# A change to a kernel

A Trainium2 kernel in Tile for eight cores. Each change is traced through the code before it is run; then its result is given, and at the end why.

## The inputs

From the reference program:

~~~python
D_MODEL = 1024
BATCH = 1
SEQ = 1024
DEPTH = 1
GRID_W = 64
CTX_LEN = 256
CHUNK = 128
Q_BLOCK = 128
EPS = 1e-6
ROPE_THETA = 10000.0
N_MOD = 6
A_HEADS = 4
A_HEAD_DIM = 64
A_WIDTH = A_HEADS * A_HEAD_DIM
ATT_Q_HEADS = 8
ATT_KV_HEADS = 2
ATT_HEAD_DIM = 64
ATT_REP = ATT_Q_HEADS // ATT_KV_HEADS
ATT_WIDTH = ATT_Q_HEADS * ATT_HEAD_DIM
ATT_KV_WIDTH = ATT_KV_HEADS * ATT_HEAD_DIM
ATT_SCALE = ATT_HEAD_DIM ** -0.5
ROPE_AXIS_DIM = ATT_HEAD_DIM // 2
ROPE_AXIS_FREQS = ROPE_AXIS_DIM // 2
C_WIDTH = 256
D_MIX = A_WIDTH + ATT_WIDTH + C_WIDTH
D_FF = 2816
OFF_AU = 0
OFF_AV = OFF_AU + A_WIDTH
OFF_Q = OFF_AV + A_WIDTH
OFF_K = OFF_Q + ATT_WIDTH
OFF_V = OFF_K + ATT_KV_WIDTH
OFF_CB = OFF_V + ATT_KV_WIDTH
OFF_CC = OFF_CB + C_WIDTH
OFF_CH = OFF_CC + C_WIDTH
D_IN = OFF_CH + C_WIDTH
kernel_name = "hybrid_parallel_heads_diffusion_trunk"
_first_inputs = setup_float32
~~~

The reference program's inputs, by name, type and shape, before any split over the cores:

~~~text
x: bfloat16 [1, 1024, 1024]
c: bfloat16 [1, 1024]
ctx: bfloat16 [1, 256, 1024]
c_ctx: bfloat16 [1024]
w_mod: bfloat16 [1, 1024, 6144]
b_mod: bfloat16 [1, 6144]
norm1_g: bfloat16 [1, 1024]
w_in: bfloat16 [1, 1024, 2048]
q_norm_g: bfloat16 [1, 64]
k_norm_g: bfloat16 [1, 64]
gmlp_w: bfloat16 [1, 4, 128, 128]
gmlp_b: bfloat16 [1, 4, 128]
conv_c_w: bfloat16 [1, 3, 256]
w_out: bfloat16 [1, 1024, 1024]
norm2_g: bfloat16 [1, 1024]
ffn_up: bfloat16 [1, 1024, 5632]
ffn_conv_w: bfloat16 [1, 3, 5632]
ffn_down: bfloat16 [1, 2816, 1024]
final_g: bfloat16 [1024]
~~~

## The kernel

This version passes the check below. Parts that the changes do not touch are left out, as marked.

~~~python
import numpy as np
import ml_dtypes
from contextlib import ExitStack
from concourse import mybir, bass
from concourse.libnrt import PhysicalAddress, get_dma_mask_from_physical, logical_to_physical_core_id
BF = mybir.dt.bfloat16
F32 = mybir.dt.float32
ALU = mybir.AluOpType
AF = mybir.ActivationFunctionType
AX = mybir.AxisListType
PSUM = bass.MemoryType.PSUM
G8 = [list(range(8))]
EPS = 1e-6
DEPTH = 3
def input_shard_spec():
    return {}
def _tables():
    t = np.arange(1024)
    row, col = (t // 64).astype(np.float64), (t % 64).astype(np.float64)
    inv = 10000.0 ** (-2.0 * np.arange(16) / 32.0)
    ang = np.stack([row[:, None] * inv, col[:, None] * inv], axis=1)
    c, s = np.cos(ang), np.sin(ang)
    cf = np.stack([c, c], axis=2).reshape(1024, 64)
    sf = np.stack([-s, s], axis=2).reshape(1024, 64)
    return np.concatenate([cf, sf], axis=1).astype(np.float32)
def _masks():
    m = np.zeros((8, 18), np.float32)
    for r in range(8):
        if r > 0:
            m[r, r - 1] = 1.0
            m[r, 16] = 1.0
        if r < 7:
            m[r, 8 + r + 1] = 1.0
            m[r, 17] = 1.0
    return m
def kernel(tc, ins, outs):
# ... lines 37 to 39 left out
    rope_d = nc.inline_tensor(_tables(), name="rope_tab")
# ... lines 41 to 57 left out
    SYNC = mybir.DependencyInfo(mybir.DependencyClass.Sync, mybir.DependencyReason.DATA)
    def after(a, b):
        tc.add_manual_dep(a.ins, b.ins.name, SYNC, reason="order")
    es = ExitStack()
    with es:
        es.enter_context(tc.manual_schedule())
        wp = es.enter_context(tc.sbuf_pool(name="wp", bufs=1))
        cp = es.enter_context(tc.sbuf_pool(name="cp", bufs=1))
        er_cm = tc.sbuf_pool(name="er", bufs=1)
        er = er_cm.__enter__()
        ps1 = tc.tile_pool(name="ps1", bufs=1, space=PSUM)
        p1 = ps1.__enter__()
        win = wp.tile([128, 8, 2048], BF, name="win", offset=0)
        wm1 = wp.tile([128, 8, 256], BF, name="wm1", offset=32768)
        wm2 = wp.tile([128, 8, 512], BF, name="wm2", offset=36864)
        wout = wp.tile([128, 8, 1024], BF, name="wout", offset=45056)
        cx = [wp.tile([128, 1024], BF, name=f"cx{t}", offset=135168 + 2048 * t) for t in range(2)]
        cv = er.tile([128, 2, 8], BF, name="cv")
        xt = cp.tile([128, 1024], BF, name="xt")
        ident = cp.tile([128, 128], BF, name="ident")
        stream = []
        def wload(dst, src, hold=None):
            d = sp.dma_start(dst, src)
            if len(stream) >= DEPTH:
                after(d, stream[-DEPTH])
            if hold is not None:
                after(d, hold)
            stream.append(d)
# ... lines 86 to 89 left out
        r1 = er.tile([10, 128], BF, name="r1")
# ... lines 91 to 97 left out
        qg = cp.tile([128, 2, 64], BF, name="qg")
        pool.dma_start(qg[:, 0, :], ins["q_norm_g"][0:1, :].partition_broadcast(128))
        pool.dma_start(qg[:, 1, :], ins["k_norm_g"][0:1, :].partition_broadcast(128))
        rope = er.tile([128, 128], F32, name="rope")
        pool.dma_start(rope[:], rope_d[bass.ds(pid * 128, 128), :])
        mk = cp.tile([128, 18], F32, name="mk")
        pool.dma_start(mk[:], mask_d[bass.ds(pid, 1), :].partition_broadcast(128))
        r2 = er.tile([18, 128], BF, name="r2")
# ... lines 106 to 108 left out
        ones = cp.tile([128, 128], BF, name="ones")
        dve.memset(ones[:], 1.0)
        wz = cp.tile([128, 512], BF, name="wz")
        dve.memset(wz[:], 0.0)
        epsb = cp.tile([128, 1], F32, name="epsb")
        dve.memset(epsb[:], EPS)
        wps = p1.tile([128, 512], F32, name="wps")
        def warm(n, rhs=None):
            for _ in range(n):
                pe.matmul(wps[:], lhsT=ones[:], rhs=wz[:] if rhs is None else rhs, start=True, stop=True)
        def rsq(dst, src):
            act.activation(dst, src, AF.Ln, bias=epsb[0:src.shape[0], :])
            return act.activation(dst, dst, AF.Exp, scale=-0.5)
        th = er.tile([128, 2, 8], F32, name="th")
        dve.tensor_scalar(th[:], cv[:], -1.0, 80.0, ALU.mult, ALU.min)
        ssq = cp.tile([128, 4], F32, name="ssq")
        rs = cp.tile([128, 4], F32, name="rs")
        junk = cp.tile([128, 1024], BF, name="junk")
        sc = cp.tile([128, 2, 8], BF, name="sc")
# ... lines 128 to 136 left out
        r1t = cp.tile([128, 10], F32, name="r1t")
        g1n, bm1 = r1t[:, 0:8], r1t[:, 8:10]
        xn = wp.tile([128, 1024], BF, name="xn", offset=129536)
        cxn = [wp.tile([128, 1024], BF, name=f"cxn{t}", offset=139264 + 2048 * t) for t in range(2)]
        hT = er.tile([128, 8, 130], BF, name="hT")
        hcT = wp.tile([128, 8, 256], BF, name="hcT", offset=147456)
        xT = cp.tile([128, 8, 128], BF, name="xT")
        xnT = er.tile([128, 8, 128], BF, name="xnT")
        cxT = wp.tile([128, 8, 256], BF, name="cxT", offset=143360)
        def trans8(src, dsts, engs):
            for half in range(2):
                tp = p1.tile([128, 4, 128], BF, name="tp", tag="tp", bufs=4)
                for k in range(4):
                    kk = half * 4 + k
                    pe.transpose(tp[:, k, :], src[:, kk * 128:(kk + 1) * 128], ident[:])
                (act.copy if engs[half] else dve.tensor_copy)(dsts(half), tp[:])
        dve.tensor_scalar(cxn[0][:], cx[0][:], rs[:, 2:3], None, ALU.mult)
        r1p = p1.tile([128, 10], BF, name="r1p", tag="tp", bufs=4)
        pe.transpose(r1p[:], r1[:], ident[0:10, 0:10])
        dve.tensor_copy(r1t[:], r1p[:])
        gm = p1.tile([128, 2, 2], F32, name="gm", tag="pj", bufs=3)
# ... lines 158 to 160 left out
        m1 = cp.tile([128, 2, 2], F32, name="m1")
        M1 = cp.tile([128, 8, 2, 2], F32, name="M1")
        m1i = dve.tensor_tensor(m1[:], gm[:], bm1.unsqueeze(2).to_broadcast([128, 2, 2]), ALU.add)
        with tc.collective(replica_groups=G8, shared_outs=[M1[:]], sems=1) as cc:
            inc = cc.remote_dma_broadcast_einops(M1[:], m1[:], remote_sem=cc.sems[0], repeat="R p t v -> S p R t v")
            cc.wait_inc(cc.sems[0], inc, acquire=[M1[:]])
        dve.tensor_scalar(xn[:], xt[:], rs[:, 0:1], None, ALU.mult)
        warm(2)
        win_q = win[:, :, 512:1024]
        wload(cx[1][:], ctx_d[128:256, :], hold=m1i)
        for k in range(2):
            wload(win[:, k * 4:k * 4 + 4, 512:1024], win_v[:, k * 4:k * 4 + 4, 512:1024])
        wload(win[:, :, 256:512], win_v[:, :, 256:512])
        r3 = er.tile([44, 3, 128], BF, name="r3")
        pool.dma_start(r3[:], f_cw.rearrange("w (t p) -> t w p", p=128))
        trans8(xn, lambda h: xnT[:, h * 4:h * 4 + 4, :], (0, 0))
        cxp = []
        for half in range(2):
            tp = p1.tile([128, 4, 128], BF, name="tp", tag="tp", bufs=4)
            for k in range(4):
                kk = half * 4 + k
                pe.transpose(tp[:, k, :], cxn[0][:, kk * 128:(kk + 1) * 128], ident[:])
            cxp.append(tp)
        warm(1)
        M1v = M1[:].rearrange("p r t v -> p (r t) v")
        A1 = cp.tile([128, 8, 2], F32, name="A1")
        dve.scalar_tensor_tensor(A1[:], M1v[:, 8:16, :], 1.0, g1n.unsqueeze(2).to_broadcast([128, 8, 2]), ALU.add, ALU.mult)
        def modul(dst, src, k, v, on_act):
            if on_act:
                act.activation(dst, src, AF.Identity, scale=A1[:, k, v:v + 1], bias=M1v[:, k, v:v + 1])
            else:
                dve.tensor_scalar(dst, src, A1[:, k, v:v + 1], M1v[:, k, v:v + 1], ALU.mult, ALU.add)
        for k in range(8):
            modul(hT[:, k, 1:129], xnT[:, k, :], k, 0, k % 3 == 1)
        for half in range(2):
            act.copy(cxT[:, half * 4:half * 4 + 4, 0:128], cxp[half][:])
        rc = er.tile([128, 2, 2, 64], F32, name="rc")
        for i in (1, 0):
            s_ = 0.125 if i == 0 else 1.0
            dve.scalar_tensor_tensor(rc[:, i, 0, :], rope[:, 0:64], s_, qg[:, i, :], ALU.mult, ALU.mult)
            gsw = qg[:, i, :].rearrange("p (a h f) -> p a h f", a=2, h=2)
            osw = rc[:, i, 1, :].rearrange("p (a h f) -> p a h f", a=2, h=2)
            rsw = rope[:, 64:128].rearrange("p (a h f) -> p a h f", a=2, h=2)
            for hh in range(2):
                dve.scalar_tensor_tensor(osw[:, :, hh, :], rsw[:, :, hh, :], s_, gsw[:, :, 1 - hh, :], ALU.mult, ALU.mult)
        act.activation(junk[:], cx[1][:], AF.Square, scale=1.0 / 32, accum_out=ssq[:, 3:4])
        kv = p1.tile([128, 256], F32, name="kv", tag="pj", bufs=3)
        for k in range(8):
            pe.matmul(kv[:], lhsT=hT[:, k, 1:129], rhs=win[:, k, 1024:1280], start=(k == 0), stop=(k == 7))
        kvs = cp.tile([128, 272], BF, name="kvs")
        KV = cp.tile([128, 8, 272], BF, name="KV")
        for e in range(2):
            pool.tensor_copy(kvs[:, 256 + 8 * e:264 + 8 * e], hT[:, :, 1 + 127 * e])
        def rope_pre(e, dst, src, b_, nh, i):
            av_ = dst.rearrange("p (h d) -> p h d", d=64)
            s3 = src.rearrange("p (h d) -> p h d", d=64)
            e.tensor_tensor(av_, s3, rc[:, i, 0, :].unsqueeze(1).to_broadcast([128, nh, 64]), ALU.mult)
            s5 = src.rearrange("p (h a t f) -> p h a t f", a=2, t=2, f=16)
            b5 = b_.rearrange("p (h a t f) -> p h a t f", a=2, t=2, f=16)
            r4 = rc[:, i, 1, :].rearrange("p (a t f) -> p a t f", a=2, t=2)
            for t in range(2):
                e.tensor_tensor(b5[:, :, :, t, :], s5[:, :, :, 1 - t, :],
                                r4[:, :, t, :].unsqueeze(1).to_broadcast([128, nh, 2, 16]), ALU.mult)
            return e.tensor_tensor(dst, dst, b_, ALU.add)
        s1 = er.tile([128, 16], F32, name="s1")
        kvf = er.tile([128, 256], F32, name="kvf")
        act.copy(kvf[:], kv[:])
        for g in range(2):
            act.activation(junk[:, g * 64:g * 64 + 64], kvf[:, g * 64:g * 64 + 64], AF.Square, scale=0.125, accum_out=s1[:, 12 + g:13 + g])
        pool.tensor_copy(kvs[:, 128:256], kvf[:, 128:256])
        xtp = []
        for half in range(2):
            tp = p1.tile([128, 4, 128], BF, name="tp", tag="tp", bufs=4)
            for k in range(4):
                kk = half * 4 + k
                pe.transpose(tp[:, k, :], xt[:, kk * 128:(kk + 1) * 128], ident[:])
            xtp.append(tp)
        kn = er.tile([128, 128], F32, name="kn")
        kr = er.tile([128, 128], BF, name="kr")
        rb = er.tile([128, 512], F32, name="rb")
        rope_pre(dve, kn[:], kvf[:, 0:128], rb[:, 0:128], 2, 1)
        rsq(s1[:, 12:14], s1[:, 12:14])
        rsq(rs[:, 3:4], ssq[:, 3:4])
        dve.tensor_tensor(kr[:].rearrange("p (h d) -> p h d", d=64), kn[:].rearrange("p (h d) -> p h d", d=64),
                          s1[:, 12:14].unsqueeze(2).to_broadcast([128, 2, 64]), ALU.mult)
        warm(4)
        rp = p1.tile([128, 150], BF, name="rp", tag="tp", bufs=4)
# ... lines 248 to 251 left out
        tk = p1.tile([128, 128], BF, name="tk", tag="tp", bufs=4)
        pe.transpose(tk[:], kr[:], ident[:])
        kvi = dve.tensor_copy(kvs[:, 0:128], tk[:])
        dve.tensor_scalar(cxn[1][:], cx[1][:], rs[:, 3:4], None, ALU.mult)
        with tc.collective(replica_groups=G8, shared_outs=[KV[:]], sems=1) as cc:
            inc = cc.remote_dma_broadcast_einops(KV[:], kvs[:], remote_sem=cc.sems[0], repeat="R p f -> S p R f")
            cc.wait_inc(cc.sems[0], inc, acquire=[KV[:]])
        gbr = cp.tile([4, 128], BF, name="gbr")
        pool.dma_start(gbr[:], ins["gmlp_b"][0])
        selt = cp.tile([4, 2, 128], BF, name="selt")
        pool.dma_start(selt[:], sel_d[:, :, :])
        for c in (0, 1536, 1792, 1280):
            wload(win[:, :, c:c + 256], win_v[:, :, c:c + 256], hold=kvi if c == 0 else None)
        wm2_v = w_mod[:, bass.ds(pid * 512 + 2048, 512)].rearrange("(p j) n -> p j n", p=128)
        for h in range(2):
# ... lines 267 to 273 left out
        def load_up(i, hold=None):
            t = wp.tile([128, 8, 2, 256], BF, name=f"wup{i}", offset=45056 + 16384 + i * 8192)
            for a in range(2):
                wload(t[:, :, a, :], up_v[:, :, a, i * 256:(i + 1) * 256], hold=hold if a == 0 else None)
            wup.append(t)
        def load_dn(i):
            t = wp.tile([128, 2, 1024], BF, name=f"wdn{i}", offset=i * 4096)
            wload(t[:], dn_v[:, 2 * i:2 * i + 2, :])
            wdn.append(t)
        def halo(dst, src, tmp, red):
            for s in range(2):
                dve.tensor_tensor(tmp[:, s, :, :], src(s), mk[:, s * 8:(s + 1) * 8].unsqueeze(1).to_broadcast([128, 8, 8]), ALU.mult)
            dve.tensor_reduce(red, tmp, AX.X, ALU.add)
            dve.tensor_copy(dst[:, :, 0], red[:, 0, :])
            dve.tensor_copy(dst[:, :, 129], red[:, 1, :])
        ht_ = cp.tile([128, 2, 8, 8], F32, name="ht_")
        hr_ = cp.tile([128, 2, 8], F32, name="hr_")
        qf = er.tile([128, 512], F32, name="qf")
        qn = wp.tile([128, 512], F32, name="qn", offset=133120)
        qr = er.tile([128, 512], BF, name="qr")
        sq = er.tile([128, 512], F32, name="sq")
        qp = p1.tile([128, 512], F32, name="qp", tag="pj", bufs=3)
        def q_proj(ks):
            for k in ks:
                pe.matmul(qp[:].rearrange("p (j g d) -> p j g d", g=2, d=64), lhsT=hT[:, k, 1:129],
                          rhs=win_q[:, k, :].rearrange("p (g j d) -> p j g d", g=2, d=64), start=(k == 0), stop=(k == 7))
        for half in range(2):
            act.copy(xT[:, half * 4:half * 4 + 4, :], xtp[half][:])
        r2t = cp.tile([128, 18], F32, name="r2t")
        act.copy(r2t[:], r2p)
        bm2, g2n = r2t[:, 0:4], r2t[:, 4:12]
        ccw = r2t[:, 12:18].rearrange("p (w t) -> p w t", w=3)
        fcwf = cp.tile([128, 3, 44], F32, name="fcwf")
        act.copy(fcwf[:], r3p)
        q_proj(range(4))
        trans8(cxn[1], lambda h: cxT[:, h * 4:h * 4 + 4, 128:256], (0, 1))
        q_proj(range(4, 8))
        modul(hcT[:, 5, :], cxT[:, 5, :], 5, 1, True)
        for k in (0, 1, 2, 3, 4, 6, 7):
            modul(hcT[:, k, :], cxT[:, k, :], k, 1, False)
        for h in range(2):
            act.copy(qf[:, h * 256:h * 256 + 256], qp[:, h * 256:h * 256 + 256])
        act.activation(sq[:], qf[:], AF.Square, scale=0.125)
        rope_pre(pool, qn[:, 0:256], qf[:, 0:256], rb[:, 0:256], 4, 0)
        rope_pre(pool, qn[:, 256:512], qf[:, 256:512], rb[:, 256:512], 4, 0)
        gw = er.tile([128, 4, 128], BF, name="gw")
        pool.dma_start(gw[:], ins["gmlp_w"][0].rearrange("h p q -> p h q"))
        kvc = [p1.tile([128, 256], F32, name=f"kvc{t}", tag="pj", bufs=3) for t in range(2)]
        for k in range(8):
            for t in range(2):
                pe.matmul(kvc[t][:], lhsT=hcT[:, k, t * 128:(t + 1) * 128], rhs=win[:, k, 1024:1280], start=(k == 0), stop=(k == 7))
        QT = [cp.tile([128, 2, 128], BF, name=f"QT{i}") for i in range(2)]
        def q_norm(e, h):
            e.tensor_tensor(qr[:, h * 256:h * 256 + 256].rearrange("p (h d) -> p h d", d=64),
                            qn[:, h * 256:h * 256 + 256].rearrange("p (h d) -> p h d", d=64),
                            s1[:, h * 4:h * 4 + 4].unsqueeze(2).to_broadcast([128, 4, 64]), ALU.mult)
        def q_trans(tq, h):
            for j in range(2):
                pe.transpose(tq[:, j, :], qr[:, h * 256 + j * 128:h * 256 + j * 128 + 128], ident[:])
        KcT = cp.tile([128, 256], BF, name="KcT")
        Vc = cp.tile([128, 2, 128], BF, name="Vc")
        kcb = er.tile([128, 2, 2, 64], BF, name="kcb")
        kg = er.tile([128, 4, 64], F32, name="kg")
        mixT = cp.tile([128, 8, 128], BF, name="mixT")
        wsT = cp.tile([128, 4, 128], BF, name="wsT")
        def projT(dsts, c0, n):
            for t, d in enumerate(dsts):
                if d is None:
                    continue
                for k in range(8):
                    pe.matmul(d, lhsT=win[:, k, c0 + t * 128:c0 + (t + 1) * 128],
                              rhs=hT[:, k, 0:130] if n == 130 else hT[:, k, 1:129], start=(k == 0), stop=(k == 7))
        gg = er.tile([128, 512], F32, name="gg")
        sqc = er.tile([128, 4, 64], F32, name="sqc")
        dve.tensor_reduce(s1[:, 0:8], sq[:].rearrange("p (h d) -> p h d", d=64), AX.X, ALU.add)
        for t in range(2):
            act.activation(sqc[:, 2 * t:2 * t + 2, :], kvc[t][:, 0:128].rearrange("p (h d) -> p h d", d=64), AF.Square, scale=0.125)
        for t in range(2):
            act.copy(Vc[:, t, :], kvc[t][:, 128:256])
        rsq(s1[:, 0:8], s1[:, 0:8])
        dve.tensor_reduce(s1[:, 8:12], sqc[:], AX.X, ALU.add)
        for t in range(2):
            dve.tensor_tensor(kg[:, 2 * t:2 * t + 2, :], kvc[t][:, 0:128].rearrange("p (h d) -> p h d", d=64),
                              qg[:, 1, :].unsqueeze(1).to_broadcast([128, 2, 64]), ALU.mult)
        halo(hT[:], lambda s: KV[:, :, 264 - 8 * s:272 - 8 * s].rearrange("p r k -> p k r"), ht_[:], hr_[:])
        rsq(s1[:, 8:12], s1[:, 8:12])
        act.preload_act_table_set("gelu_apprx_tanh_and_others")
        avu = p1.tile([128, 512], F32, name="avu", tag="pj", bufs=3)
        for k in range(8):
            pe.matmul(avu[:, 0:256], lhsT=hT[:, k, 1:129], rhs=win[:, k, 256:512], start=(k == 0), stop=(k == 7))
        projT([avu[:, 256:384]], 0, 128)
        q_norm(dve, 0)
        q_norm(pool, 1)
        tk2 = p1.tile([128, 2, 128], BF, name="tk2", tag="tp", bufs=4)
        tq0 = p1.tile([128, 2, 128], BF, name="tq", tag="tp", bufs=4)
        q_trans(tq0, 0)
        dve.tensor_tensor(kcb[:].rearrange("p t g d -> p (t g) d"), kg[:], s1[:, 8:12].unsqueeze(2).to_broadcast([128, 4, 64]), ALU.mult)
        dve.tensor_copy(QT[0][:], tq0[:])
        projT([None, avu[:, 384:512]], 0, 128)
        for t in range(2):
            pe.transpose(tk2[:, t, :], kcb[:, t, :, :], ident[:])
        dve.tensor_copy(KcT[:], tk2[:].rearrange("p t n -> p (t n)"))
        act.activation(gg[:], avu[:], AF.Gelu_apprx_tanh)
        act.preload_act_table_set("natural_log_exp_and_others")
        cbs = cp.tile([128, 2, 128], F32, name="cbs")
        m2 = cp.tile([128, 4], F32, name="m2")
        M2 = cp.tile([128, 8, 4], F32, name="M2")
        M2v = M2[:].rearrange("p r t -> p (r t)")
        G1 = M2v[:, 0:8]
        B2 = M2v[:, 8:16]
        A2 = cp.tile([128, 8], F32, name="A2")
        g2r = xt[:].rearrange("p (f n) -> p f n", f=8)
        ps1.__exit__(None, None, None)
        for i in range(5):
            load_up(i)
            load_dn(i)
        ps2 = tc.tile_pool(name="ps2", bufs=1, space=PSUM, reuse_waits="tile")
        p2 = ps2.__enter__()
        SS = [p2.tile([128, 1536], F32, name=f"S{i}", offset=6144 * i) for i in range(2)]
        TT = [p2.tile([128, 512], F32, name=f"T{i}", offset=12288 + 2048 * i) for i in range(2)]
        Sb = [SS[i][:, 0:1280] for i in range(2)]
        pt0 = TT[0][:, 0:256].bitcast(BF).rearrange("p (t n) -> p t n", n=128)
        pt1 = TT[1][:, 0:384].bitcast(BF).rearrange("p (t n) -> p t n", n=128)
        Oa = TT[0][:, 256:512].rearrange("p (j g d) -> p j g d", g=2, d=64)
        Op = [Oa[:, j % 2, :, :] for j in range(4)]
        Pb = [wp.tile([128, 1280], BF, name=f"P{i}", offset=126976 + i * 2560) for i in range(2)]
        PTb = [wp.tile([128, 10, 128], BF, name=f"PT{i}", offset=135168 + i * 2560) for i in range(2)]
        sums = cp.tile([128, 8], F32, name="sums")
        nmx = cp.tile([128, 8], F32, name="nmx")
        rin = cp.tile([128, 8], F32, name="rin")
        Ob = cp.tile([128, 8, 64], BF, name="Ob")
        def scores(n):
            j, g = n // 2, n % 2
            pr = slice(g * 64, g * 64 + 64)
            S = Sb[n % 2]
            q_ = QT[j // 2][pr, j % 2, :]
            for r in range(2):
                pe.matmul(S[:, r * 512:(r + 1) * 512], lhsT=q_, rhs=KV[pr, r * 4:(r + 1) * 4, 0:128], start=True, stop=True)
            pe.matmul(S[:, 1024:1280], lhsT=q_, rhs=KcT[pr, :], start=True, stop=True)
        def rowmax(n):
            dve.tensor_reduce(nmx[:, n:n + 1], Sb[n % 2], AX.X, ALU.max, negate=True)
        def expo(n):
            act.activation(Pb[n % 2][:], Sb[n % 2], AF.Exp, bias=nmx[:, n:n + 1], accum_out=sums[:, n:n + 1])
        def transp(n):
            for t in range(10):
                pe.transpose(pt0[:, t, :] if t < 4 else pt1[:, t - 4, :], Pb[n % 2][:, t * 128:(t + 1) * 128], ident[:])
        def evac_a(n):
            act.copy(PTb[n % 2][:, 0:4, :], pt0)
        def evac_d(n):
            dve.tensor_copy(PTb[n % 2][:, 4:10, :], pt1)
        def pv(n):
            g = n % 2
            for t in range(10):
                rhs = KV[:, t, 128 + g * 64:192 + g * 64] if t < 8 else Vc[:, t - 8, g * 64:g * 64 + 64]
                pe.matmul(Op[n // 2][:, g, :], lhsT=PTb[n % 2][:, t, :], rhs=rhs, start=(t == 0), stop=(t == 9))
        Obv = Ob[:].rearrange("p (g j) d -> p j g d", g=2)
        def normo(j):
            dve.tensor_tensor(Obv[:, j:j + 2, :, :], Oa, rin[:, 2 * j:2 * j + 4].rearrange("p (j g) -> p j g", g=2).unsqueeze(3).to_broadcast([128, 2, 2, 64]), ALU.mult)
        mo = [None] * 8
        def mo_part(f, ks, first, last):
            for i, k in enumerate(ks):
                pe.matmul(mo[f][:, 0:128], lhsT=wout[:, k, f * 128:(f + 1) * 128], rhs=mixT[:, k, :],
                          start=(first and i == 0), stop=(last and i == len(ks) - 1))
        def o_trans(dst, hs):
            for i, t in enumerate(hs):
                pe.transpose(dst[:, i, :], Ob[:, 2 * t:2 * t + 2, :], ident[:])
        ug = gg[:, 256:512].rearrange("p (t n) -> p t n", t=2)
        vg = gg[:, 0:256].rearrange("p (h d) -> p h d", d=64)
        mu = cp.tile([128, 4], F32, name="mu")
        var = cp.tile([128, 4], F32, name="var")
        vsq = cp.tile([128, 4, 64], F32, name="vsq")
        vln = cp.tile([128, 4, 64], BF, name="vln")
        zz = cp.tile([128, 2, 130], F32, name="zz")
        ccs = cp.tile([128, 2, 130], F32, name="ccs")
        yy = cp.tile([128, 2, 128], F32, name="yy")
        y2 = vsq[:].rearrange("p h d -> p (h d)").rearrange("p (t n) -> p t n", t=2)
        def short_conv():
            for w in range(3):
                dst = yy[:] if w == 0 else y2
                pool.tensor_tensor(dst, zz[:, :, w:w + 128], ccw[:, w, :].unsqueeze(2).to_broadcast([128, 2, 128]), ALU.mult)
                if w:
                    pool.tensor_tensor(yy[:], yy[:], y2, ALU.add)
            pool.tensor_tensor(mixT[:, 6:8, :], cbs[:], yy[:], ALU.mult)
        scores(0)
        rowmax(0)
        scores(1)
        rowmax(1)
        expo(0)
        expo(1)
        slot = TT[1][:, 384:512]
        pcc = TT[0][:, 0:260].rearrange("p (t n) -> p t n", t=2)
        pch = TT[1][:, 0:260].rearrange("p (t n) -> p t n", t=2)
        tq1 = TT[0][:, 260:388].bitcast(BF).rearrange("p (t n) -> p t n", t=2)
        q_trans(tq1, 1)
        projT([pcc[:, t, :] for t in range(2)], 1536, 130)
        dve.tensor_copy(QT[1][:], tq1)
        dve.tensor_copy(ccs[:], pcc)
        projT([pch[:, t, :] for t in range(2)], 1792, 130)
        for _ in range(8):
            pe.matmul(TT[0][:, 388:512], lhsT=ones[:], rhs=wz[:, 0:124], start=True, stop=True)
        scores(2)
        dve.tensor_tensor(zz[:], pch, ccs[:], ALU.mult)
        rowmax(2)
        dve.tensor_reduce(mu[:], vg, AX.X, ALU.add)
        dve.tensor_scalar(mu[:], mu[:], 1.0 / 64, None, ALU.mult)
        pool.tensor_tensor(vg, vg, mu[:].unsqueeze(2).to_broadcast([128, 4, 64]), ALU.subtract)
        pool.tensor_tensor(vsq[:], vg, vg, ALU.mult)
        for n in range(8):
            if 0 < n < 6:
                scores(n + 2)
            if n > 0:
                pv(n - 1)
            transp(n)
            if n in (1, 2):
                projT([slot] if n == 1 else [None, slot], 1280, 128)
            elif n == 3:
                gm2 = TT[1][:, 384:388]
                for t in range(4):
                    for j in range(8):
                        pe.matmul(gm2[:, t:t + 1], lhsT=wm2[:, j, t * 128:(t + 1) * 128], rhs=sc[:, 0, j:j + 1], start=(j == 0), stop=(j == 7))
            elif n < 7:
                for _ in range((3, 0, 0, 0, 3, 4, 8)[n]):
                    pe.matmul(slot, lhsT=ones[:], rhs=wz[:, 0:128], start=True, stop=True)
            if 0 < n < 7:
                expo(n + 1)
            if 0 < n < 6:
                rowmax(n + 2)
            if n == 4:
                dve.reciprocal(rin[:, 0:4], sums[:, 0:4])
            evac_a(n)
            evac_d(n)
            if n == 7:
                dve.reciprocal(rin[:, 4:8], sums[:, 4:8])
            if n in (1, 2):
                dve.tensor_copy(cbs[:, n - 1, :], slot)
            if n == 3:
                dve.tensor_tensor(m2[:], gm2, bm2, ALU.add)
                with tc.collective(replica_groups=G8, shared_outs=[M2[:]], sems=1) as cc:
                    inc = cc.remote_dma_broadcast_einops(M2[:], m2[:], remote_sem=cc.sems[0], repeat="R p t -> S p R t")
                    cc.wait_inc(cc.sems[0], inc, acquire=[M2[:]])
            if n == 2:
                dve.tensor_reduce(var[:], vsq[:], AX.X, ALU.add)
                dve.tensor_scalar(var[:], var[:], 1.0 / 64, None, ALU.mult)
            if n == 3:
                rsq(var[:], var[:])
                pool.tensor_tensor(vln[:], vg, var[:].unsqueeze(2).to_broadcast([128, 4, 64]), ALU.mult)
                short_conv()
            if n == 4:
                normo(0)
            if n == 6:
                pool.tensor_copy(g2r, M2v[:, 24:32].unsqueeze(2).to_broadcast([128, 8, 128]))
                b2 = p2.tile([128, 512], F32, name="b2", offset=4096)
                to = b2[:, 0:128].bitcast(BF).rearrange("p (t n) -> p t n", t=2)
                mx = b2[:, 256:512].rearrange("p (t n) -> p t n", t=2)
                mo[1] = p2.tile([128, 512], F32, name="mo1", offset=2048)
                tw = mo[1][:, 256:512].bitcast(BF).rearrange("p (h n) -> p h n", h=4)
                o_trans(to, (0, 2))
                for h in range(4):
                    pe.transpose(tw[:, h, :], gw[:, h, :], ident[:])
                dve.tensor_copy(mixT[:, 2:5:2, :], to)
                act.copy(wsT[:], tw)
        for f in (0, 1, 3, 4, 5):
            if f != 1:
                mo[f] = p2.tile([128, 512], F32, name=f"mo{f}", offset=2048 * f)
            mo_part(f, (6, 7, 2, 4), True, False)
            if f == 0:
                for t in range(2):
                    for h in (2 * t, 2 * t + 1):
                        pe.matmul(mx[(h % 2) * 64:(h % 2) * 64 + 64, t, :], lhsT=vln[:, h, :], rhs=wsT[:, h, :], start=True, stop=False)
                    pe.matmul(mx[:, t, :], lhsT=selt[:, t, :], rhs=gbr[:], start=False, stop=True)
            if f == 1:
                pv(7)
        dve.tensor_tensor(mixT[:, 0:2, :], mx, ug, ALU.mult)
        normo(2)
        mo[2] = p2.tile([128, 512], F32, name="mo2", offset=4096)
        to2 = TT[1][:, 0:128].bitcast(BF).rearrange("p (t n) -> p t n", t=2)
        o_trans(to2, (1, 3))
        for f in (0, 1, 3, 4, 5):
            mo_part(f, (0, 1), False, False)
        mo_part(2, (6, 7, 2, 4, 0, 1), True, False)
        mo[6], mo[7] = mo[0], mo[1]
        dve.tensor_copy(mixT[:, 3:6:2, :], to2)
        dve.scalar_tensor_tensor(A2[:], M2v[:, 16:24], 1.0, g2n, ALU.add, ALU.mult)
        er_cm.__exit__(None, None, None)
        wk = es.enter_context(tc.sbuf_pool(name="wk", bufs=2, reuse_waits="tile"))
        lt = es.enter_context(tc.sbuf_pool(name="lt", bufs=1, reuse_waits="tile"))
        x1T = lt.tile([128, 8, 128], F32, name="x1T")
        x1b = KV[:].rearrange("p r f -> p (r f)")[:, 0:1024].rearrange("p (f n) -> p f n", f=8)
        sq2 = junk[:].rearrange("p (f n) -> p f n", f=8)
        u2 = lt.tile([128, 8, 128], F32, name="u2")
        msq = TT[0][:, 0:128]
        for f in range(8):
            mo_part(f, (3, 5) if f < 6 else (2, 3, 4, 5, 6, 7, 0, 1), f >= 6, True)
            dve.scalar_tensor_tensor(x1T[:, f, :], mo[f][:, 0:128], G1[:, f:f + 1], xT[:, f, :], ALU.mult, ALU.add)
            act.activation(sq2[:, f, :], x1T[:, f, :], AF.Square, scale=1.0 / 32)
            pool.tensor_copy(x1b[:, f, :], x1T[:, f, :])
        for f in range(8):
            pe.matmul(msq, lhsT=ones[:], rhs=sq2[:, f, :], start=(f == 0), stop=(f == 7))
        rr = ccs[:, 0, 0:128]
        rri = rsq(rr, msq)
        g2p = []
        for h in range(2):
            g2p.append(p2.tile([128, 512], F32, name=f"g2p{h}", offset=2048 * (4 + h)))
            for t in range(4):
                pe.matmul(g2p[h][:, t * 128:(t + 1) * 128], lhsT=g2r[:, h * 4 + t, :], rhs=ident[:], start=True, stop=True)
        tx = TT[1][:].bitcast(BF).rearrange("p (f n) -> p f n", n=128)
        for f in range(8):
            pe.transpose(tx[:, f, :], x1b[:, f, :], ident[:])
        x1 = lt.tile([128, 1024], BF, name="x1")
        g2b = lt.tile([128, 1024], F32, name="g2b")
        h2T = lt.tile([128, 8, 130], BF, name="h2T")
        hb = lt.tile([128, 2, 8], BF, name="hb")
        hf = lt.tile([128, 2, 8], F32, name="hf")
        HB = lt.tile([128, 8, 2, 8], BF, name="HB")
        for e in range(2):
            c = 127 * e
            dve.scalar_tensor_tensor(hf[:, e, :], x1T[:, :, c], rr[:, c:c + 1], A2[:], ALU.mult, ALU.mult)
        hbi = dve.tensor_tensor(hb[:], hf[:], B2.unsqueeze(1).to_broadcast([128, 2, 8]), ALU.add)
        with tc.collective(replica_groups=G8, shared_outs=[HB[:]], sems=1) as cc:
            inc = cc.remote_dma_broadcast_einops(HB[:], hb[:], remote_sem=cc.sems[0], repeat="R p e k -> S p R e k")
            cc.wait_inc(cc.sems[0], inc, acquire=[HB[:]])
        for k in range(8):
            dve.scalar_tensor_tensor(u2[:, k, :], x1T[:, k, :], A2[:, k:k + 1], rr, ALU.mult, ALU.mult)
            if k % 4 == 3:
                dve.tensor_scalar(h2T[:, k, 1:129], u2[:, k, :], B2[:, k:k + 1], None, ALU.add)
            else:
                act.activation(h2T[:, k, 1:129], u2[:, k, :], AF.Identity, bias=B2[:, k:k + 1])
        fg = lt.tile([128, 1024], BF, name="fg")
# ... lines 602 to 607 left out
        ps4 = tc.tile_pool(name="ps4", bufs=1, space=PSUM, reuse_waits="tile")
        p4 = ps4.__enter__()
        us = [p4.tile([128, 130], F32, name=f"u{i}", offset=2048 * i) for i in range(6)]
        dn = [p4.tile([128, 512], F32, name=f"dn{i}", offset=12288 + 2048 * i) for i in range(2)]
        gts = [None] * 22
        YOn = [wp.tile([128, 1024], BF, name=f"YOn{r}", offset=45056 + 2048 * r) for r in range(1, 4)]
        YOb = [wp.tile([128, 4, 512], BF, name=f"YOb{i}", offset=45056 + 8192 + 4096 * i) for i in range(2)]
# ... lines 615 to 617 left out
        def down(i):
            for n in range(2):
                pe.matmul(dn[n][:], lhsT=gts[i][:], rhs=wdn[i // 2][:, i % 2, n * 512:(n + 1) * 512], start=(i == 0), stop=(i == 21))
        def up(i, a, cols):
            wt = wup[i // 2]
            c0 = (i % 2) * 128
            for k in range(8):
                pe.matmul(us[(2 * i + a) % 6][:, cols], lhsT=wt[:, k, a, c0:c0 + 128], rhs=h2T[:, k, cols], start=(k == 0), stop=(k == 7))
        def conv(i, a):
            u_ = us[(2 * i + a) % 6]
            ti = a * 22 + i
            t1 = wk.tile([128, 128], F32, name="t1", tag=f"t1{a}", bufs=2)
            act.activation(t1[:], u_[:, 1:129], AF.Copy, scale=fcwf[:, 1, ti:ti + 1])
            t2 = wk.tile([128, 128], F32, name="t2", tag=f"t2{a}", bufs=2)
            dve.scalar_tensor_tensor(t2[:], u_[:, 0:128], fcwf[:, 0, ti:ti + 1], t1[:], ALU.mult, ALU.add)
            t3 = wk.tile([128, 128], F32, name="t3", tag=f"t3{a}", bufs=2)
            dve.scalar_tensor_tensor(t3[:], u_[:, 2:130], fcwf[:, 2, ti:ti + 1], t2[:], ALU.mult, ALU.add)
            return t3
        def fin(i, cvd):
            sg = wk.tile([128, 128], F32, name="sg", tag="sg", bufs=2)
            act.activation(sg[:], cvd[1][:], AF.Silu)
            gt = wk.tile([128, 128], BF, name="gt", tag="gt", bufs=5)
            (dve if i == 21 else pool).tensor_tensor(gt[:], sg[:], cvd[0][:], ALU.mult)
            gts[i] = gt
# ... lines 642 to 676 left out
        x2 = wp.tile([128, 1024], F32, name="x2", offset=61440)
        xg = wp.tile([128, 1024], F32, name="xg", offset=61440 + 4096)
        fs = cp.tile([128, 4], F32, name="fs")
        fr = lt.tile([128, 1], F32, name="fr")
        yo = wp.tile([128, 1024], BF, name="yo", offset=61440 + 8192)
# ... lines 682 to 701 left out
                def phys(r):
                    return logical_to_physical_core_id(arm.logical - rank + r, arm.node_id_4, trn_type="TRN2")
# ... lines 704 to 723 left out
~~~

## The check

Each version is built for the chip and then run in the instruction-level simulator with its race detector on. The run must end, and the outputs must be finite and agree with the reference within bounds. A version can fail by a data race, a semaphore race, a deadlock, NaN or inf, wrong values, a read of memory that it has not written, or a refusal by the build. The simulator fills memory that was never written with NaN and refuses most reads of bytes that still belong to an earlier tile. Tile gives a tile its slot at its first write; tiles of one tag take their slots in the order in which the code first writes them, while other ready work may be reordered; a deadlock over slots is found when the kernel is built.

## Change 1, to the kernel above

~~~diff
--- before.py
+++ after.py
@@ -192,10 +192,9 @@
                 dve.tensor_scalar(dst, src, A1[:, k, v:v + 1], M1v[:, k, v:v + 1], ALU.mult, ALU.add)
         for k in range(8):
             modul(hT[:, k, 1:129], xnT[:, k, :], k, 0, k % 3 == 1)
-        for half in range(2):
-            act.copy(cxT[:, half * 4:half * 4 + 4, 0:128], cxp[half][:])
+        act.copy(cxT[:, 0:4, 0:128], cxp[0][:])
         rc = er.tile([128, 2, 2, 64], F32, name="rc")
-        for i in (1, 0):
+        def rope_tab(i):
             s_ = 0.125 if i == 0 else 1.0
             dve.scalar_tensor_tensor(rc[:, i, 0, :], rope[:, 0:64], s_, qg[:, i, :], ALU.mult, ALU.mult)
             gsw = qg[:, i, :].rearrange("p (a h f) -> p a h f", a=2, h=2)
@@ -203,7 +202,8 @@
             rsw = rope[:, 64:128].rearrange("p (a h f) -> p a h f", a=2, h=2)
             for hh in range(2):
                 dve.scalar_tensor_tensor(osw[:, :, hh, :], rsw[:, :, hh, :], s_, gsw[:, :, 1 - hh, :], ALU.mult, ALU.mult)
-        act.activation(junk[:], cx[1][:], AF.Square, scale=1.0 / 32, accum_out=ssq[:, 3:4])
+        rope_tab(1)
+        dve.tensor_copy(cxT[:, 4:8, 0:128], cxp[1][:])
         kv = p1.tile([128, 256], F32, name="kv", tag="pj", bufs=3)
         for k in range(8):
             pe.matmul(kv[:], lhsT=hT[:, k, 1:129], rhs=win[:, k, 1024:1280], start=(k == 0), stop=(k == 7))
@@ -240,6 +240,7 @@
         rb = er.tile([128, 512], F32, name="rb")
         rope_pre(dve, kn[:], kvf[:, 0:128], rb[:, 0:128], 2, 1)
         rsq(s1[:, 12:14], s1[:, 12:14])
+        act.activation(junk[:], cx[1][:], AF.Square, scale=1.0 / 32, accum_out=ssq[:, 3:4])
         rsq(rs[:, 3:4], ssq[:, 3:4])
         dve.tensor_tensor(kr[:].rearrange("p (h d) -> p h d", d=64), kn[:].rearrange("p (h d) -> p h d", d=64),
                           s1[:, 12:14].unsqueeze(2).to_broadcast([128, 2, 64]), ALU.mult)
@@ -252,6 +253,8 @@
         tk = p1.tile([128, 128], BF, name="tk", tag="tp", bufs=4)
         pe.transpose(tk[:], kr[:], ident[:])
         kvi = dve.tensor_copy(kvs[:, 0:128], tk[:])
+        rope_tab(0)
+        dve.tensor_copy(xT[:, 4:8, :], xtp[1][:])
         dve.tensor_scalar(cxn[1][:], cx[1][:], rs[:, 3:4], None, ALU.mult)
         with tc.collective(replica_groups=G8, shared_outs=[KV[:]], sems=1) as cc:
             inc = cc.remote_dma_broadcast_einops(KV[:], kvs[:], remote_sem=cc.sems[0], repeat="R p f -> S p R f")
@@ -297,8 +300,7 @@
             for k in ks:
                 pe.matmul(qp[:].rearrange("p (j g d) -> p j g d", g=2, d=64), lhsT=hT[:, k, 1:129],
                           rhs=win_q[:, k, :].rearrange("p (g j d) -> p j g d", g=2, d=64), start=(k == 0), stop=(k == 7))
-        for half in range(2):
-            act.copy(xT[:, half * 4:half * 4 + 4, :], xtp[half][:])
+        act.copy(xT[:, 0:4, :], xtp[0][:])
         r2t = cp.tile([128, 18], F32, name="r2t")
         act.copy(r2t[:], r2p)
         bm2, g2n = r2t[:, 0:4], r2t[:, 4:12]
@@ -375,7 +377,6 @@
         dve.tensor_copy(KcT[:], tk2[:].rearrange("p t n -> p (t n)"))
         act.activation(gg[:], avu[:], AF.Gelu_apprx_tanh)
         act.preload_act_table_set("natural_log_exp_and_others")
-        cbs = cp.tile([128, 2, 128], F32, name="cbs")
         m2 = cp.tile([128, 4], F32, name="m2")
         M2 = cp.tile([128, 8, 4], F32, name="M2")
         M2v = M2[:].rearrange("p r t -> p (r t)")
@@ -395,7 +396,8 @@
         pt0 = TT[0][:, 0:256].bitcast(BF).rearrange("p (t n) -> p t n", n=128)
         pt1 = TT[1][:, 0:384].bitcast(BF).rearrange("p (t n) -> p t n", n=128)
         Oa = TT[0][:, 256:512].rearrange("p (j g d) -> p j g d", g=2, d=64)
-        Op = [Oa[:, j % 2, :, :] for j in range(4)]
+        Ob2 = TT[1][:, 384:512].rearrange("p (g d) -> p g d", d=64)
+        Op = [Oa[:, 0, :, :], Oa[:, 1, :, :], Ob2, Oa[:, 0, :, :]]
         Pb = [wp.tile([128, 1280], BF, name=f"P{i}", offset=126976 + i * 2560) for i in range(2)]
         PTb = [wp.tile([128, 10, 128], BF, name=f"PT{i}", offset=135168 + i * 2560) for i in range(2)]
         sums = cp.tile([128, 8], F32, name="sums")
@@ -427,8 +429,8 @@
                 rhs = KV[:, t, 128 + g * 64:192 + g * 64] if t < 8 else Vc[:, t - 8, g * 64:g * 64 + 64]
                 pe.matmul(Op[n // 2][:, g, :], lhsT=PTb[n % 2][:, t, :], rhs=rhs, start=(t == 0), stop=(t == 9))
         Obv = Ob[:].rearrange("p (g j) d -> p j g d", g=2)
-        def normo(j):
-            dve.tensor_tensor(Obv[:, j:j + 2, :, :], Oa, rin[:, 2 * j:2 * j + 4].rearrange("p (j g) -> p j g", g=2).unsqueeze(3).to_broadcast([128, 2, 2, 64]), ALU.mult)
+        def normo(j, src, c):
+            dve.tensor_tensor(Obv[:, j:j + c, :, :], src, rin[:, 2 * j:2 * j + 2 * c].rearrange("p (j g) -> p j g", g=2).unsqueeze(3).to_broadcast([128, c, 2, 64]), ALU.mult)
         mo = [None] * 8
         def mo_part(f, ks, first, last):
             for i, k in enumerate(ks):
@@ -453,7 +455,6 @@
                 pool.tensor_tensor(dst, zz[:, :, w:w + 128], ccw[:, w, :].unsqueeze(2).to_broadcast([128, 2, 128]), ALU.mult)
                 if w:
                     pool.tensor_tensor(yy[:], yy[:], y2, ALU.add)
-            pool.tensor_tensor(mixT[:, 6:8, :], cbs[:], yy[:], ALU.mult)
         scores(0)
         rowmax(0)
         scores(1)
@@ -463,88 +464,88 @@
         slot = TT[1][:, 384:512]
         pcc = TT[0][:, 0:260].rearrange("p (t n) -> p t n", t=2)
         pch = TT[1][:, 0:260].rearrange("p (t n) -> p t n", t=2)
-        tq1 = TT[0][:, 260:388].bitcast(BF).rearrange("p (t n) -> p t n", t=2)
-        q_trans(tq1, 1)
+        tq1 = slot.bitcast(BF).rearrange("p (t n) -> p t n", t=2)
+        gm2 = slot[:, 0:4]
         projT([pcc[:, t, :] for t in range(2)], 1536, 130)
-        dve.tensor_copy(QT[1][:], tq1)
         dve.tensor_copy(ccs[:], pcc)
         projT([pch[:, t, :] for t in range(2)], 1792, 130)
-        for _ in range(8):
-            pe.matmul(TT[0][:, 388:512], lhsT=ones[:], rhs=wz[:, 0:124], start=True, stop=True)
+        dve.tensor_reduce(mu[:], vg, AX.X, ALU.add)
+        dve.tensor_scalar(mu[:], mu[:], 1.0 / 64, None, ALU.mult)
+        for _ in range(7):
+            pe.matmul(TT[0][:, 260:512], lhsT=ones[:], rhs=wz[:, 0:252], start=True, stop=True)
         scores(2)
         dve.tensor_tensor(zz[:], pch, ccs[:], ALU.mult)
-        rowmax(2)
-        dve.tensor_reduce(mu[:], vg, AX.X, ALU.add)
-        dve.tensor_scalar(mu[:], mu[:], 1.0 / 64, None, ALU.mult)
         pool.tensor_tensor(vg, vg, mu[:].unsqueeze(2).to_broadcast([128, 4, 64]), ALU.subtract)
         pool.tensor_tensor(vsq[:], vg, vg, ALU.mult)
+        rowmax(2)
+        short_conv()
         for n in range(8):
             if 0 < n < 6:
                 scores(n + 2)
             if n > 0:
                 pv(n - 1)
             transp(n)
-            if n in (1, 2):
-                projT([slot] if n == 1 else [None, slot], 1280, 128)
-            elif n == 3:
-                gm2 = TT[1][:, 384:388]
-                for t in range(4):
+            if n == 0:
+                q_trans(tq1, 1)
+            elif n in (2, 3):
+                for t in (2 * n - 4, 2 * n - 3):
                     for j in range(8):
                         pe.matmul(gm2[:, t:t + 1], lhsT=wm2[:, j, t * 128:(t + 1) * 128], rhs=sc[:, 0, j:j + 1], start=(j == 0), stop=(j == 7))
-            elif n < 7:
-                for _ in range((3, 0, 0, 0, 3, 4, 8)[n]):
+            elif n in (1, 4):
+                for _ in range(2):
                     pe.matmul(slot, lhsT=ones[:], rhs=wz[:, 0:128], start=True, stop=True)
             if 0 < n < 7:
                 expo(n + 1)
             if 0 < n < 6:
                 rowmax(n + 2)
-            if n == 4:
-                dve.reciprocal(rin[:, 0:4], sums[:, 0:4])
             evac_a(n)
             evac_d(n)
-            if n == 7:
-                dve.reciprocal(rin[:, 4:8], sums[:, 4:8])
-            if n in (1, 2):
-                dve.tensor_copy(cbs[:, n - 1, :], slot)
+            if n == 0:
+                dve.tensor_copy(QT[1][:], tq1)
+            if n in (2, 3):
+                dve.tensor_tensor(m2[:, 2 * n - 4:2 * n - 2], gm2[:, 2 * n - 4:2 * n - 2], bm2[:, 2 * n - 4:2 * n - 2], ALU.add)
             if n == 3:
-                dve.tensor_tensor(m2[:], gm2, bm2, ALU.add)
                 with tc.collective(replica_groups=G8, shared_outs=[M2[:]], sems=1) as cc:
                     inc = cc.remote_dma_broadcast_einops(M2[:], m2[:], remote_sem=cc.sems[0], repeat="R p t -> S p R t")
                     cc.wait_inc(cc.sems[0], inc, acquire=[M2[:]])
-            if n == 2:
+            if n == 5:
+                dve.reciprocal(rin[:, 0:4], sums[:, 0:4])
+                normo(0, Oa, 2)
                 dve.tensor_reduce(var[:], vsq[:], AX.X, ALU.add)
                 dve.tensor_scalar(var[:], var[:], 1.0 / 64, None, ALU.mult)
-            if n == 3:
+            if n == 6:
                 rsq(var[:], var[:])
                 pool.tensor_tensor(vln[:], vg, var[:].unsqueeze(2).to_broadcast([128, 4, 64]), ALU.mult)
-                short_conv()
-            if n == 4:
-                normo(0)
-            if n == 6:
                 pool.tensor_copy(g2r, M2v[:, 24:32].unsqueeze(2).to_broadcast([128, 8, 128]))
                 b2 = p2.tile([128, 512], F32, name="b2", offset=4096)
                 to = b2[:, 0:128].bitcast(BF).rearrange("p (t n) -> p t n", t=2)
                 mx = b2[:, 256:512].rearrange("p (t n) -> p t n", t=2)
                 mo[1] = p2.tile([128, 512], F32, name="mo1", offset=2048)
                 tw = mo[1][:, 256:512].bitcast(BF).rearrange("p (h n) -> p h n", h=4)
+                pcb = mo[1][:, 0:256].rearrange("p (t n) -> p t n", t=2)
                 o_trans(to, (0, 2))
                 for h in range(4):
                     pe.transpose(tw[:, h, :], gw[:, h, :], ident[:])
+                projT([pcb[:, t, :] for t in range(2)], 1280, 128)
                 dve.tensor_copy(mixT[:, 2:5:2, :], to)
                 act.copy(wsT[:], tw)
-        for f in (0, 1, 3, 4, 5):
-            if f != 1:
-                mo[f] = p2.tile([128, 512], F32, name=f"mo{f}", offset=2048 * f)
+                dve.reciprocal(rin[:, 4:6], sums[:, 4:6])
+                normo(2, Ob2.unsqueeze(1), 1)
+                dve.tensor_tensor(mixT[:, 6:8, :], pcb, yy[:], ALU.mult)
+        dve.reciprocal(rin[:, 6:8], sums[:, 6:8])
+        for f in (0, 3, 4, 5):
+            mo[f] = p2.tile([128, 512], F32, name=f"mo{f}", offset=2048 * f)
+        for f in (0, 3, 4, 5, 1):
             mo_part(f, (6, 7, 2, 4), True, False)
             if f == 0:
                 for t in range(2):
                     for h in (2 * t, 2 * t + 1):
                         pe.matmul(mx[(h % 2) * 64:(h % 2) * 64 + 64, t, :], lhsT=vln[:, h, :], rhs=wsT[:, h, :], start=True, stop=False)
                     pe.matmul(mx[:, t, :], lhsT=selt[:, t, :], rhs=gbr[:], start=False, stop=True)
-            if f == 1:
+            if f == 4:
                 pv(7)
         dve.tensor_tensor(mixT[:, 0:2, :], mx, ug, ALU.mult)
-        normo(2)
+        normo(3, Oa[:, 0:1, :, :], 1)
         mo[2] = p2.tile([128, 512], F32, name="mo2", offset=4096)
         to2 = TT[1][:, 0:128].bitcast(BF).rearrange("p (t n) -> p t n", t=2)
         o_trans(to2, (1, 3))
~~~

### Trace

1. The diff, hunk by hunk.
 - The `cxp` evacuation is split: half 0 stays on `act`, half 1 goes to `dve`. The rope table loop becomes `rope_tab(i)`.
 - `rope_tab(1)` and the `cxT[:, 4:8, 0:128]` copy now precede `kv`. The Square of `cx[1]` moves behind the first `rsq(s1[:, 12:14], ...)`.
 - `rope_tab(0)` and the `xT[:, 4:8, :]` copy follow `kvi`; the second `xT` copy on `act` goes.
 - `cbs` is removed.
 - `Op` becomes `[Oa0, Oa1, Ob2, Oa0]`, with `Ob2` = `TT[1]` columns 384:512. `normo` takes source and count.
 - `short_conv` loses its last multiply and is called before the loop.
 - `tq1` and `gm2` move into `slot` (`TT[1]` 384:512), and the fillers change.
 - The 1280 projection moves from n = 1, 2 into `pcb` (bank of `mo[1]`, columns 0:256) at n = 6.
 - The `var` reduce moves from n = 2 to n = 5, its `rsq` from n = 3 to n = 6, `normo(0)` from n = 4 to n = 5.
 - The `mo` order becomes 0, 3, 4, 5, 1, with `pv(7)` after f = 4.

2. Tag "tp", 4 slots. In order: two tiles of `trans8(xn)`, two `cxp`, two `xtp`, `rp`, `tk`, two of `trans8(cxn[1])`, `tq`, `tk2`. Could a new evacuation sit behind the instruction needing its slot? `tk` takes the slot of `cxp[0]` or of `cxp[1]`, and those copies are issued on `act` and `dve` ahead of `kv`. For the `trans8(cxn[1])` tiles, `tk` and `xtp[1]` are both read on `dve` ahead of the write of `cxn[1]`: by `kvi`, and by a copy that now comes earlier, behind `kvi` and `rope_tab(0)`. No cycle arises.

3. Does any reader get `rc` or `rs[:, 3:4]` too early? `rope_pre(dve, kn...)` uses index 1, written by `rope_tab(1)`. The query calls on `pool` use index 0, and `rope_tab(0)` is written earlier in the code. `rsq(rs[:, 3:4], ssq[:, 3:4])` follows the moved Square directly, and `cxn[1]` reads after it. All of these are ordered data dependencies.

4. `slot` against `Ob2`, the same 128 columns. Trips:
 - n = 0: `q_trans(tq1, 1)`, then the `QT[1]` copy.
 - n = 1: two fillers.
 - n = 2: `gm2` columns 0 and 1, then `m2[:, 0:2]`.
 - n = 3: columns 2 and 3, then `m2[:, 2:4]` and the collective.
 - n = 4: two fillers.
 - n = 5: `pv(4)` writes `Ob2[:, 0]`.
 - n = 6: `pv(5)` writes `Ob2[:, 1]`, then `normo(2, Ob2.unsqueeze(1), 1)`.

 No filler runs after n = 4 because of `elif n in (1, 4)`. `QT[1]` is first needed by `scores(4)` at n = 2. The columns are used in turn.

5. `Oa` reuse: `pv(0)` to `pv(3)` run at n = 1 to 4, and `normo(0, Oa, 2)` at n = 5 reads both halves. `pv(6)` at n = 7 then restarts `Oa[:, 0]`, and `pv(7)` comes after the loop, before `normo(3, Oa[:, 0:1, :, :], 1)`. Could a bank-wide `first_mm` clear hurt an open sum? The Trainium skill, on PSUM, says it clears the bits of the whole bank over the quadrants written, not the data. Each ten-step `pv` group finishes on the tensor queue before the next group or transpose there, so no partial sum is open.

6. `pcb`: fp32 columns 0:256 of `mo[1]`; `tw` covers 256:512, so they are disjoint. `mo[1]` and `b2` lie in banks 1 and 2 of `SS[0]`, whose last reader, `expo(6)`, is at n = 5. `mo_part(1, ...)` later restarts columns 0:128 after the `dve` multiply read them. That multiply has one PSUM operand, `pcb`, and one SBUF operand, `yy`, which is legal on VectorE.

7. Late use of `win`: `load_dn(i)` places tiles at `i*4096`, over `win` (bytes 0 to 32768). Those loads are written ahead of the 1280 projection, now at n = 6. Does the tensor queue need anything queued behind them before then? Its n = 6 work needs `Ob`, `gw`, `ident`, `hT` and `win`, besides `Pb`, `PTb`, `KV` and `Vc`, none of which printed code loads after `load_dn(0)`. The release of `win` moves later, without a visible cycle.

8. `short_conv` and its scratch. The untouched line reads `y2 = vsq[:].rearrange("p h d -> p (h d)").rearrange("p (t n) -> p t n", t=2)`. So `y2` is the same 256 fp32 values per partition as `vsq`. Order after the change:
 - `pool.tensor_tensor(vsq[:], vg, vg, ALU.mult)` fills `vsq` with squares.
 - `rowmax(2)`, then `short_conv()`. For w = 0, `yy` is written; for w = 1, `dst = y2` overwrites `vsq` with `zz[:, :, 1:129]` times tap 1; for w = 2 it is overwritten with tap 2 products.
 - At n = 5, `dve.tensor_reduce(var[:], vsq[:], AX.X, ALU.add)`.

9. Does anything still read the squares before the overwrite? The old reduce stood at n = 2, and the old `short_conv` at n = 3, hence the alias was harmless. That reduce is removed from n = 2, and the only remaining one is at n = 5. The tracked dependency makes it wait for the overwriting products, so this is not a race: on every schedule `var` receives conv products.

10. What value follows? `var[:, h]` becomes 1/64 of the sum over 64 tokens of `zz * ccw` tap 2 for one channel and half of one `t` block. `zz` is `pch * ccs`, a signed product of two linear projections, and nothing makes the sums positive. Over 128 partitions by 4 columns by 8 cores, some sums will be negative, far beyond `EPS` = 1e-6.

11. At n = 6, `rsq(var[:], var[:])` runs `act.activation(dst, src, AF.Ln, bias=epsb[...])`, then Exp with scale -0.5. The logarithm of a negative number is NaN, and Exp keeps it. `vln` = `vg * var` is then NaN on those partitions. The matmul with `lhsT=vln[:, h, :]` contracts over partitions, so one NaN row reaches the whole of `mx` for that head. It passes into `mixT[:, 0:2, :]`, the `mo` sums, `x1T` and the outputs. Were Ln to return a finite number there, the values would still be wrong.

12. Remaining places. `mixT[:, 6:8, :]` is now written on `dve` at n = 6 from `pcb` and the finished `yy`, before `mo_part(0, (6, 7, 2, 4), ...)`. `rin[:, 4:6]` and `rin[:, 6:8]` are each written before their `normo`; `expo(7)` at n = 6 has written `sums[:, 7:8]`. `A2` and `g2r` still follow the M2 collective. Nothing here fails earlier.

13. Weighing: slots, PSUM columns and orders close. The fault is that hoisting `short_conv()` above the moved `var` reduce destroys `vsq` through `y2`. It is met on every schedule. The forecast is that NaN will appear at the Ln of a negative `var`, with merely wrong values as the less likely form.

Verdict before the run: it produces NaN or inf (chance of passing: 3 in 100).

### Result

The version produced NaN or inf.

~~~text
concourse.bass_interp.WorkerFailure: Worker process crashed during simulation: 1 (exit code 1), 2 (exit code 1), 3 (exit code 1), 4 (exit code 1), 5 (exit code 1), 6 (exit code 1), 7 (exit code 1), 8 (exit code 1)
Worker 1 raised bass_rust.NonfiniteError: dt.float32@var_518_set:[[4, 128], [1, 4]]_acted has 263 nan elements, 51.3671875%
(The other workers' errors are in this exception's `raised`, and on stderr.)
~~~

## Trying a fix

Steps 8 to 11 found it. The 263 NaN elements of 512 (51.3671875%, shape 128 by 4) belong to worker 1 and match `var` after the Ln in `rsq(var[:], var[:])`: the reduce at n = 5 sums convolution products that `short_conv()` wrote over `vsq` through `y2`. A separate scratch keeps both moves.

~~~diff
--- before.py
+++ after.py
@@ -449,5 +449,6 @@
         ccs = cp.tile([128, 2, 130], F32, name="ccs")
         yy = cp.tile([128, 2, 128], F32, name="yy")
-        y2 = vsq[:].rearrange("p h d -> p (h d)").rearrange("p (t n) -> p t n", t=2)
+        yw = cp.tile([128, 2, 128], F32, name="yw")
+        y2 = yw[:]
         def short_conv():
             for w in range(3):
~~~

With `yw` of its own, no write to `vsq` stands between the squares and the reduce at n = 5, so `var` is a mean of squares and Ln stays finite. `yw` takes 1024 bytes per partition in `cp`, exactly what the removed `cbs` took, so the pool's total returns to that of the passing kernel. The shared PSUM columns after n = 6 recount cleanly, though the run did not reach the final comparison; that is the remaining risk. Chance of passing: 90 in 100.

The patched version passed the check.

The pass confirms that separate scratch keeps the squares until the reduce at n = 5, and the complete check met no second fault; the patched version was not run on a chip. The patch cures the fault and gives up no part of the change, only the 1024 bytes that `cbs` had freed. Another place to mend is the `var` reduce, which could go back ahead of `short_conv()`. The moved PSUM uses passed together, so none is proven alone.

## Why change 1 failed

The deciding rule comes from the code: a buffer's last read must precede its reuse, and tracked dependencies keep the written order, wrong or not. The earlier kernel held the same alias, protected by the reduce at n == 2 ahead of `short_conv()` at n == 3.

A chip would be harmed too: the code puts the wrong operand in the variance on every schedule, whatever Ln returns there (not run).

The trace in hindsight. Steps 8 to 11 decided it. Two earlier statements are wrong, without effect on the verdict. Step 1 says that `gm2` moves into `slot`, but its old place `TT[1][:, 384:388]` already was `slot[:, 0:4]`; of the two, `tq1` alone moved. Step 2's list of tag "tp" leaves out `r1p`, the first printed tile of that tag, which changes none of the distances it uses. Recounted: `expo(6)` falls at n = 5; `pv(5)` at n = 6. The result settles step 11's doubt whether Ln of a negative stays finite in the simulator: it gives NaN. The spread through `mx` to the outputs was not run, since the run stopped at `var`. The patched version, which differs only in where `y2` lies, supports the closures of steps 2 to 7 and 12. Step 7 speaks only of printed loads, and step 2 takes it that the left-out lines make no further tile of tag "tp"; the deciding steps rest on printed lines.

To carry over. When a change moves a function that writes scratch, or the reader of a buffer, look up every view of that buffer under another name and check that the last read of the old contents still comes before the first scratch write.
